# The sample path's final output projection: matmul layout, the `fs_row` fold, and the queue and waits of the `fsw` weight loads

A Trainium2 kernel in raw Bass, reviewed for correctness before it was run.

## The reference

~~~python
import jax, jax.numpy as jnp
from jax import lax
import numpy as np
D_MODEL = 1024
BATCH = 1
SEQ = 1024
DEPTH = 2
DEC_BATCH = 8
DEC_SEQ = 1
PAST_LEN = 512
PAGE_SIZE = 128
N_A_LAYERS = DEPTH // 2
N_B_LAYERS = DEPTH - N_A_LAYERS
CHUNK = 128
CM_EXPAND = 2
CM_WIDTH = CM_EXPAND * D_MODEL
CM_GROUPS = 8
CM_GROUP_DIM = CM_WIDTH // CM_GROUPS
FA_HEAD_DIM = 64
FA_HEADS = D_MODEL // FA_HEAD_DIM
FA_WIDTH = FA_HEADS * FA_HEAD_DIM
Q_BLOCK = 128
DEEPNORM_ALPHA = (2.0 * DEPTH) ** 0.25
DEEPNORM_BETA = (8.0 * DEPTH) ** -0.25
FORGET_BIAS_INIT = 2.0
LN_EPS = 1e-5
kernel_name = 'hybrid_gmlp_fox_yoco_step'
def layer_norm(x, g, b):
    xf = x.astype(jnp.float32)
    mu = jnp.mean(xf, axis=-1, keepdims=True)
    var = jnp.mean(jnp.square(xf - mu), axis=-1, keepdims=True)
    y = (xf - mu) * lax.rsqrt(var + LN_EPS) * g.astype(jnp.float32) + b.astype(jnp.float32)
    return y.astype(x.dtype)
def ada_modulation(c, w_ada, b_ada):
    m = (jax.nn.silu(c) @ w_ada + b_ada)[:, None, :]
    return m[..., :D_MODEL], m[..., D_MODEL:2 * D_MODEL], m[..., 2 * D_MODEL:]
def spatial_gate(vn, w_s, b_s):
    rows = vn.shape[1]
    causal = jnp.tril(jnp.ones((rows, rows), dtype=bool))
    w = jnp.where(causal[None], w_s[:, :rows, :rows], 0.0)
    return jnp.einsum('gts,nsgd->ntgd', w, vn) + b_s[:, :rows].T[None, :, :, None]
def chunk_mlp_mixer(h, w_in, b_in, ln_v_g, ln_v_b, w_s, b_s, w_out, b_out):
    n, s, _ = h.shape
    p = h @ w_in + b_in
    u = jax.nn.gelu(p[..., :CM_WIDTH])
    v = jax.nn.gelu(p[..., CM_WIDTH:2 * CM_WIDTH])
    z = p[..., 2 * CM_WIDTH:]
    vn = layer_norm(v, ln_v_g, ln_v_b)
    rows = min(s, CHUNK)
    sg = spatial_gate(vn.reshape(n * (s // rows), rows, CM_GROUPS, CM_GROUP_DIM), w_s, b_s)
    y = (u * sg.reshape(n, s, CM_WIDTH) * jax.nn.silu(z)) @ w_out + b_out
    return y, vn
def shared_kv(xs, kv_w, kv_b):
    n, s, _ = xs.shape
    p = xs @ kv_w + kv_b
    k = p[..., :FA_WIDTH].reshape(n, s, FA_HEADS, FA_HEAD_DIM)
    v = p[..., FA_WIDTH:2 * FA_WIDTH].reshape(n, s, FA_HEADS, FA_HEAD_DIM)
    logf = jax.nn.log_sigmoid(p[..., 2 * FA_WIDTH:].astype(jnp.float32))
    return k, v, logf
def forget_attend(q, c_q, q_pos, k, v, c_k, k_pos):
    logits = jnp.einsum('nqhd,nkhd->nhqk', q, k).astype(jnp.float32) * (FA_HEAD_DIM ** -0.5)
    decay = jnp.swapaxes(c_q, 1, 2)[..., :, None] - jnp.swapaxes(c_k, 1, 2)[..., None, :]
    causal = k_pos[None, :] <= q_pos[:, None]
    logits = jnp.where(causal, logits + decay, -jnp.inf)
    p = jax.nn.softmax(logits, axis=-1)
    return jnp.einsum('nhqk,nkhd->nqhd', p.astype(v.dtype), v)
def forgetting_attention_mixer(h, k, v, c_k, c_q, q_pos, k_pos, w_in, b_in, w_out, b_out):
    n, s, _ = h.shape
    p = h @ w_in + b_in
    q = p[..., :FA_WIDTH].reshape(n, s, FA_HEADS, FA_HEAD_DIM)
    z = p[..., FA_WIDTH:]
    blk = Q_BLOCK if s % Q_BLOCK == 0 else s
    nb = s // blk
    qb = jnp.swapaxes(q.reshape(n, nb, blk, FA_HEADS, FA_HEAD_DIM), 0, 1)
    cb = jnp.swapaxes(c_q.reshape(n, nb, blk, FA_HEADS), 0, 1)
    pb = q_pos.reshape(nb, blk)
    o = lax.map(lambda a: forget_attend(a[0], a[1], a[2], k, v, c_k, k_pos), (qb, cb, pb))
    o = jnp.swapaxes(o, 0, 1).reshape(n, s, FA_WIDTH)
    return (o * jax.nn.silu(z)) @ w_out + b_out
def setup_inputs(seed: int = 0) -> dict:
    key = jax.random.key(seed)
    ks = jax.random.split(key, 32)
    f32 = jnp.float32
    def nrm(k, shape, scale):
        return scale * jax.random.normal(k, shape, f32)
    n_pages = PAST_LEN // PAGE_SIZE
    n_used = DEC_BATCH * n_pages
    n_phys = n_used + n_used // 4
    x_prompt = nrm(ks[0], (BATCH, SEQ, D_MODEL), 1.0)
    x_sample = nrm(ks[1], (DEC_BATCH, DEC_SEQ, D_MODEL), 1.0)
    c_prompt = nrm(ks[2], (BATCH, D_MODEL), 1.0)
    c_sample = nrm(ks[3], (DEC_BATCH, D_MODEL), 1.0)
    cache_k = nrm(ks[4], (n_phys, PAGE_SIZE, FA_HEADS, FA_HEAD_DIM), 1.0)
    cache_v = nrm(ks[5], (n_phys, PAGE_SIZE, FA_HEADS, FA_HEAD_DIM), 1.0)
    cache_logf = jax.nn.log_sigmoid(FORGET_BIAS_INIT + jax.random.normal(ks[6], (n_phys, PAGE_SIZE, FA_HEADS), f32))
    page_table = jax.random.permutation(ks[7], n_phys)[:n_used].reshape(DEC_BATCH, n_pages).astype(jnp.int32)
    w_ada = nrm(ks[8], (DEPTH, D_MODEL, 3 * D_MODEL), 0.1 * D_MODEL ** -0.5)
    b_ada = nrm(ks[9], (DEPTH, 3 * D_MODEL), 0.02)
    ln_g = 1.0 + nrm(ks[10], (DEPTH, D_MODEL), 0.02)
    ln_b = nrm(ks[11], (DEPTH, D_MODEL), 0.02)
    cm_w_in = nrm(ks[12], (N_A_LAYERS, D_MODEL, 3 * CM_WIDTH), D_MODEL ** -0.5)
    cm_b_in = nrm(ks[13], (N_A_LAYERS, 3 * CM_WIDTH), 0.02)
    cm_ln_v_g = 1.0 + nrm(ks[14], (N_A_LAYERS, CM_WIDTH), 0.02)
    cm_ln_v_b = nrm(ks[15], (N_A_LAYERS, CM_WIDTH), 0.02)
    cm_w_s = nrm(ks[16], (N_A_LAYERS, CM_GROUPS, CHUNK, CHUNK), CHUNK ** -0.5)
    cm_b_s = 1.0 + nrm(ks[17], (N_A_LAYERS, CM_GROUPS, CHUNK), 0.02)
    cm_w_out = nrm(ks[18], (N_A_LAYERS, CM_WIDTH, D_MODEL), DEEPNORM_BETA * CM_WIDTH ** -0.5)
    cm_b_out = nrm(ks[19], (N_A_LAYERS, D_MODEL), 0.02)
    kv_w = nrm(ks[20], (D_MODEL, 2 * FA_WIDTH + FA_HEADS), D_MODEL ** -0.5)
    kv_b = nrm(ks[21], (2 * FA_WIDTH + FA_HEADS,), 0.02).at[2 * FA_WIDTH:].add(FORGET_BIAS_INIT)
    fa_w_in = nrm(ks[22], (N_B_LAYERS, D_MODEL, 2 * FA_WIDTH), D_MODEL ** -0.5)
    fa_b_in = nrm(ks[23], (N_B_LAYERS, 2 * FA_WIDTH), 0.02)
    fa_w_out = nrm(ks[24], (N_B_LAYERS, FA_WIDTH, D_MODEL), DEEPNORM_BETA * FA_WIDTH ** -0.5)
    fa_b_out = nrm(ks[25], (N_B_LAYERS, D_MODEL), 0.02)
    return {'x_prompt': x_prompt, 'x_sample': x_sample, 'c_prompt': c_prompt, 'c_sample': c_sample,
            'cache_k': cache_k, 'cache_v': cache_v, 'cache_logf': cache_logf, 'page_table': page_table,
            'w_ada': w_ada, 'b_ada': b_ada, 'ln_g': ln_g, 'ln_b': ln_b,
            'cm_w_in': cm_w_in, 'cm_b_in': cm_b_in, 'cm_ln_v_g': cm_ln_v_g, 'cm_ln_v_b': cm_ln_v_b,
            'cm_w_s': cm_w_s, 'cm_b_s': cm_b_s, 'cm_w_out': cm_w_out, 'cm_b_out': cm_b_out,
            'kv_w': kv_w, 'kv_b': kv_b,
            'fa_w_in': fa_w_in, 'fa_b_in': fa_b_in, 'fa_w_out': fa_w_out, 'fa_b_out': fa_b_out}
def reference(x_prompt, x_sample, c_prompt, c_sample, cache_k, cache_v, cache_logf, page_table,
              w_ada, b_ada, ln_g, ln_b,
              cm_w_in, cm_b_in, cm_ln_v_g, cm_ln_v_b, cm_w_s, cm_b_s, cm_w_out, cm_b_out,
              kv_w, kv_b, fa_w_in, fa_b_in, fa_w_out, fa_b_out):
    def run_trunk(x, c, past):
        n, s, _ = x.shape
        pos0 = 0 if past is None else past[0].shape[1]
        q_pos = pos0 + jnp.arange(s, dtype=jnp.int32)
        k_pos = jnp.arange(pos0 + s, dtype=jnp.int32)
        chunk_rows = []
        new_rows = None
        shared = None
        for layer in range(DEPTH):
            if layer == N_A_LAYERS:
                k_new, v_new, logf_new = shared_kv(x, kv_w, kv_b)
                new_rows = (k_new, v_new, logf_new)
                if past is None:
                    k_all, v_all, logf_all = k_new, v_new, logf_new
                else:
                    k_all = jnp.concatenate([past[0], k_new], axis=1)
                    v_all = jnp.concatenate([past[1], v_new], axis=1)
                    logf_all = jnp.concatenate([past[2].astype(jnp.float32), logf_new], axis=1)
                shared = (k_all, v_all, jnp.cumsum(logf_all, axis=1))
            shift, scale, gate = ada_modulation(c, w_ada[layer], b_ada[layer])
            h = x * (1.0 + scale) + shift
            if layer < N_A_LAYERS:
                f, vn = chunk_mlp_mixer(h, cm_w_in[layer], cm_b_in[layer], cm_ln_v_g[layer], cm_ln_v_b[layer],
                                        cm_w_s[layer], cm_b_s[layer], cm_w_out[layer], cm_b_out[layer])
                chunk_rows.append(vn)
            else:
                j = layer - N_A_LAYERS
                k_all, v_all, c_all = shared
                f = forgetting_attention_mixer(h, k_all, v_all, c_all, c_all[:, pos0:], q_pos, k_pos,
                                               fa_w_in[j], fa_b_in[j], fa_w_out[j], fa_b_out[j])
            x = layer_norm(DEEPNORM_ALPHA * x + (1.0 + gate) * f, ln_g[layer], ln_b[layer])
        return x, new_rows, chunk_rows
    y_prompt, rows_p, _ = run_trunk(x_prompt, c_prompt, None)
    k_prompt, v_prompt, logf_prompt = rows_p
    db = page_table.shape[0]
    k_past = cache_k[page_table].reshape(db, -1, FA_HEADS, FA_HEAD_DIM)
    v_past = cache_v[page_table].reshape(db, -1, FA_HEADS, FA_HEAD_DIM)
    logf_past = cache_logf[page_table].reshape(db, -1, FA_HEADS)
    y_sample, rows_s, chunk_rows_s = run_trunk(x_sample, c_sample, (k_past, v_past, logf_past))
    k_sample, v_sample, logf_sample = rows_s
    chunk_v_sample = jnp.stack(chunk_rows_s)
    return (y_prompt, y_sample, k_prompt, v_prompt, logf_prompt, k_sample, v_sample, logf_sample, chunk_v_sample)
_drawn_inputs = setup_inputs
def setup_inputs(seed=0):
    import zlib
    import numpy as np
    out = dict(_drawn_inputs(seed))
    spreads = {}
    factors = {'cache_logf': 3.112,
     'cm_ln_v_g': 2.754,
     'cm_ln_v_b': 2.75,
     'cm_b_s': 8.0,
     'cm_b_out': 3.965,
     'fa_b_in': 8.0,
     'fa_b_out': 3.978}
    for name, (base, spread) in spreads.items():
        noise = np.random.default_rng([zlib.crc32(name.encode()), seed]).standard_normal(out[name].shape)
        drawn = base * np.exp(spread * noise) if base else spread * noise
        out[name] = __import__('jax').numpy.asarray(drawn.astype(out[name].dtype))
    for name, factor in factors.items():
        out[name] = (out[name] * factor).astype(out[name].dtype)
    return out
~~~

## The kernel before

This version passed the check below.

Parts that the change does not touch are left out, as marked.

~~~python
from contextlib import ExitStack
import concourse.bass as bass
from concourse import mybir
F32 = mybir.dt.float32
F32R = mybir.dt.float32r
BF16 = mybir.dt.bfloat16
I32 = mybir.dt.int32
ACT = mybir.ActivationFunctionType
ALU = mybir.AluOpType
AX = mybir.AxisListType
P = 128
D = 1024
KB = D // P
T = 1024
TT = T // P
NS = 8
TA = T + NS
TH = TA // 3
W = 2 * D
WB = W // P
H = 16
HD = 64
NP = 4
PAST = NP * P
HALF = 512
ALPHA = 4.0 ** 0.25
EPS = 1e-5
SCALE = HD ** -0.5
MASKED = -1e30
U_V, U_ZU, U_OUT, U_F, U_B, U_FA = 0, WB, 3 * WB, 5 * WB, 5 * WB + 1, 5 * WB + 1 + 4 * KB
U_FS = U_FA + KB
U_AGAIN = 4 * WB
TE = 5 * P
COLS = {}
# ... lines 35 to 39 left out
N_COLS = _n
# ... lines 41 to 46 left out
def trunk(nc, units, w_ada0, w_ada, c_t, x_t, cols_d, ws_t, bs_row, ln_rows, table, cache_k, cache_v, cache_f,
          y_out, ys_out, k_out, v_out, f_out, kqv_s_out, vn_out):
    ctx = ExitStack()
    with ctx:
        sems = {}
        def S(name):
            if name not in sems:
                sems[name] = ctx.enter_context(nc.semaphore(name))
            return sems[name]
        BASE = 16512
        R1 = BASE
        R2 = R1 + 2 * KB * TA * 4
        RW = R2 + WB * TA * 4
        R3 = RW + 6 * 4096
        RC = R3 + 45216
# ... lines 62 to 81 left out
        V = at("V", [P, WB, TT, P], F32, R2 + 512)
# ... lines 83 to 109 left out
        KA = at("KA", [P, 2, T], F32R, R1 + 32768)
        QA = at("QA", [P, 2, T], F32R, R1 + 40960)
        KX = at("KX", [P, 2, T], F32R, R1 + 49152)
# ... lines 113 to 121 left out
        ckb = at("ckb", [P, 2, T], F32, R3 + 36864)
        fp = at("fp", [H, TA], F32, R3)
        fe = at("fe", [H, TA], F32, R3 + 20480)
        f_ones = at("f_ones", [H, T], F32, R3 + 28672)
        fc = at("fc", [H, T], F32, R3 + 12288)
        y2_hi = at("y2_hi", [P, KB, T], F32R, R1 + 32768)
        y2_lo = at("y2_lo", [P, KB, T], F32R, R2 + 32768)
        r2T = at("r2T", [P, KB, T], F32, R1)
        pages = at("pages", [P, 4, NP, D], F32, R2)
        qtok1 = at("qtok1", [NS, D], F32, R2 + 32768)
        xb2 = at("xb2", [P, 2, T], F32, R3)
        g_row = at("g_row", [P, D], F32, R3 + 12288)
        b_row = at("b_row", [P, D], F32, R3 + 36864)
        fg2 = at("fg2", [P, 2, HALF], F32, R3 + 16384)
        PZ = at("PZ", [P, NP, NS, 2 * H], F32, R1 + 32768)
        xh2 = at("xh2", [P, 2, D], F32, R1 + 49152)
        yo = at("yo", [P, 2, D], F32, R1 + 57344)
        qbs = [at("qb0", [P, D], F32, R3 + 36864), at("qb1", [P, D], F32, R3 + 12288)]
        qtok = at("qtok", [NS, D], F32, R3 + 20480)
        mask8 = at("mask8", [NS, NS, H], F32, R2 + 65536)
        omask = at("omask", [P, D], F32, R3 + 20480)
        ktok = at("ktok", [NS, D], F32, R3 + 24576)
        vtok = at("vtok", [NS, D], F32, R3 + 28672)
        qk_new = at("qk_new", [NS, D], F32, R3 + 32768)
        scol = at("scol", [P, NP, NS, H], F32, R3 + 43008)
        fpg = at("fpg", [P, NP, NS, H], F32, R3 + 40960)
        fsw = at("fsw", [P, KB, KB, P], F32, RW)
        fs_row = at("fs_row", [NS, D], F32, R3 + 24576)
        cd = at("cd", [P, PAST + 1], F32, R3 + 32768)
        Ld = at("Ld", [P, PAST + 1], F32, R3 + 8192)
        cols = const("cols", [P, N_COLS])
        ident = const("ident", [P, P])
        identb = const("identb", [P, P], BF16)
        ones = const("ones", [P, P])
        maskb = const("maskb", [P, P], BF16)
        ccol = const("ccol", [P, H, TT])
        mT = const("mT", [P, 48, 9])
        one_p = const("one_p", [P, KB])
        xS = const("xS", [P, KB, NS])
        rc = at("rc", [P, HALF], F32, const_end[0])
        zth = at("zth", [P, HALF], F32, const_end[0])
        vS = const("vS", [P, WB, NS])
        vnS = const("vnS", [P, WB, NS])
        sq = const("sq", [P, WB, NS])
        sgS = const("sgS", [P, WB, NS])
        rS = const("rS", [P, KB, NS])
        x1S = const("x1S", [P, KB, 9])
        hS = const("hS", [P, KB, 9])
        kqvzS = const("kqvzS", [P, 4, KB, 9])
        red = const("red", [P, NS])
        mean = const("mean", [P, NS])
        rsd = const("rsd", [P, NS])
        mv = const("mv", [P, TT, 2])
        vr = const("vr", [P, TT])
        vnm = const("vnm", [P, TT])
# ... lines 177 to 189 left out
        samp = const("samp", [P, P])
        fold4 = const("fold4", [P, 9])
        maskp = const("maskp", [P, NS])
        ex = at("ex", [NS, 2, NS, H], F32, R3 + 10272)
# ... lines 194 to 197 left out
        dn = const("dn", [P, 4])
        oS = at("oS", [P, KB, NS], F32, R3 + 12032)
        ptab = const("ptab", [1, NS * NP], I32)
        def col(name, i=None):
# ... lines 202 to 210 left out
        ps = [ctx.enter_context(nc.psum_tensor(f"bank{i}{i + 1}", [P, 2, 512], F32)) for i in (0, 2, 4, 6)]
        def bank(b):
            return ps[b // 2][:, b % 2, :]
        SUMS = {1: 3, 2: 3, 3: 4}
        def pair(n):
            return ps[n][:, :, :].rearrange("p a b -> p (a b)")
        KIND = (0, 2, 1, 3)
        FOLD_AT = (5, 3, 2, 2)
# ... lines 219 to 225 left out
        def columns(t):
            return slice(t * P, (t + 1) * P)
        def ln_pair(t, n0):
            return 1 if n0 == 0 else t % 2
# ... lines 230 to 233 left out
        FORWARD_AT = {0: 0, 2: 1, 5: 2, 8: 3, 11: 4}
        BACK_AT = {2: 0, 5: 1, 8: 2, 11: 3, 14: 4}
# ... lines 236 to 241 left out
        scr_x = nc.dram_tensor("scr_x", [KB, P, T], F32, kind="Internal").ap()
        scr_c = nc.dram_tensor("scr_c", [H, T], F32, kind="Internal").ap()
        scr_q = nc.dram_tensor("scr_q", [NS, D], F32, kind="Internal").ap()
        block = ctx.enter_context(nc.Block())
        @block.sync
        def _(sp):
            def fetch(u, slot):
                sp.dma_start(raw[:, slot, :, :], units[u - WB if isinstance(u, int) and u >= U_AGAIN else u, :, :, :]).then_inc(S(f"raw_in{slot}"), 16)
            sp.dma_start(cT[:, :, :], c_t).then_inc(S("c_in"), 16)
            sp.dma_start(cols[:, :], cols_d).then_inc(S("c_in"), 16)
# ... lines 252 to 266 left out
            def load(u, slot, i=None):
                wait(sp, S("lo_ready"), u - 1)
                fetch(u, slot)
            with sp.Fori(0, WB // 2 - 1) as i:
# ... lines 271 to 298 left out
            def load_b(j, q):
# ... lines 300 to 302 left out
                if isinstance(j, int) and 4 * j + q == 0:
                    sp.wait_ge(S("lo_ready"), U_F)
                settle(sp, S("settled"))
                fetch(U_B + 4 * j + KIND[q] if isinstance(j, int) else U_B - WB + 4 * j + KIND[q], (q + 1) % 2)
# ... lines 307 to 312 left out
                                     KA[(1 - a) * HD:(2 - a) * HD, h, :].bitcast(F32)).then_inc(S("kx_in"), 16)
            for m in range(6):
                load_b(m // 4, m % 4)
            with sp.Fori(0, KB - 2) as j:
                load_swapped(j)
                for m in range(6, 10):
                    load_b(j + m // 4, m % 4)
            load_swapped(KB - 2)
            for q in (2, 3):
                load_b(KB - 1, q)
            sp.wait_ge(S("mm"), 12 * KB - 5)
            load(U_FA, U_FA % 2)
            sp.wait_ge(S("mm"), 12 * KB - 2)
            load(U_FA + 1, (U_FA + 1) % 2)
            load_swapped(KB - 1)
            sp.wait_ge(S("v_hl"), KB)
            sp.wait_ge(S("pv_done"), 24 * KB)
            sp.wait_ge(S("scr_x_out0"), 16 * TT // 2)
            sp.wait_ge(S("scr_x_out1"), 16 * TT // 2)
            for b in range(KB):
                if b >= 2:
                    load(U_FA + b, (U_FA + b) % 2)
                    sp.wait_ge(S("r2_ready"), 2 * b - 2)
                sp.dma_start(xb2[:, b % 2, :], scr_x[b, :, :]).then_inc(S(f"xb2_in{b % 2}"), 16)
            sp.wait_ge(S("pages_used"), NS)
            sp.dma_start(g_row[:, :], ln_rows[0:1, :].broadcast_to([P, D])).then_inc(S("rows_in"), 16)
            sp.dma_start(b_row[:, :], ln_rows[1:2, :].broadcast_to([P, D])).then_inc(S("rows_in"), 16)
            sp.wait_ge(S("r2_ready"), 2 * KB)
            sp.wait_ge(S("lo_ready"), U_FS)
            sp.wait_ge(S("fa_mm"), 2 * KB)
            for b in range(KB):
                sp.dma_start(fsw[:, b, :, :], units[U_FA - WB + b, :, :, :]).then_inc(S("fsw_in"), 16)
            for t in range(TT):
                sp.wait_ge(S("yo_ready"), t + 1)
                sp.dma_start(y_out[t * P:(t + 1) * P, :], yo[:, t % 2, :]).then_inc(S(f"y_out{t % 2}"), 16)
            sp.wait_ge(S("y_out0"), 16 * TT // 2)
            sp.wait_ge(S("y_out1"), 16 * TT // 2)
            sp.wait_ge(S("ys_ready"), 1)
            sp.dma_start(ys_out, rS[:, :, :]).then_inc(S("ys_out"), 16)
            sp.wait_ge(S("ys_out"), 16)
        @block.gpsimd
        def _(pool):
            g = nc.gpsimd
            g.memset(ident[:, :], 1.0).then_inc(S("pc"), 1)
            g.memset(ones[:, :], 1.0).then_inc(S("pc"), 1)
            g.memset(maskb[:, :], MASKED).then_inc(S("pc"), 1)
            g.memset(identb[:, :], 1.0).then_inc(S("pc"), 1)
            g.memset(maskp[:, :], 1.0).then_inc(S("pc"), 1)
            pool.wait_ge(S("pc"), 5)
            for m in (ident, identb):
                g.affine_select(out=m[:, :], in_=m[:, :], compare_op=ALU.is_equal, fill=0.0, base=0,
                                pattern=[[-1, P]], channel_multiplier=1).then_inc(S("pc"), 1)
            g.affine_select(out=maskb[:, :], in_=maskb[:, :], compare_op=ALU.is_gt, fill=0.0, base=0,
                            pattern=[[-1, P]], channel_multiplier=1).then_inc(S("pc"), 1)
            g.affine_select(out=maskp[:, :], in_=maskp[:, :], compare_op=ALU.is_ge, fill=0.0, base=0,
                            pattern=[[-H, NS]], channel_multiplier=1).then_inc(S("pc"), 1)
            pool.wait_ge(S("pc"), 9)
            g.affine_select(out=maskp[:, :], in_=maskp[:, :], compare_op=ALU.is_ge, fill=0.0, base=H - 1,
                            pattern=[[H, NS]], channel_multiplier=-1).then_inc(S("pc"), 1)
# ... lines 372 to 491 left out
            pool.wait_ge(S("scr_q"), 16)
            pool.wait_ge(S("zs_done"), 4 * KB)
            pool.wait_ge(S("v_out"), 16 * KB)
            pool.wait_ge(S("k_out"), 16 * KB)
            pool.wait_ge(S("vt_done"), KB)
            p_low(KB - 1, 0)
            pool.wait_ge(S("nl_ready"), 16 * KB)
            load_q(0, 0)
            load_q(1, 1)
            for c in range(1, 12):
                p_low(KB - 1, c)
            load_f(0)
            load_f(1)
            with pool.Fori(1, NS // 2) as i:
                for s in range(2):
                    load_q(2 * i + s, s)
                    pool.wait_ge(S("pages_used"), 2 * i + s - 1)
                    load_set(cache_k, 2 * i + s, s)
                    load_f(2 * i + s)
            for b in range(NS):
                if b < 2:
                    pool.wait_ge(S("pages_used"), NS - 1 + b)
                elif b == 2:
                    pool.wait_ge(S("fa_mm"), 2 * KB)
                elif b >= 4:
                    pool.wait_ge(S("pages_used"), NS + b - 3)
                load_values(b, b % 4)
            for name, n in (("vn_out", 16), ("k_out", 16 * KB), ("v_out", 16 * KB), ("kqv_s_out", 16)):
                pool.wait_ge(S(name), n)
        @block.scalar
        def _(act):
            A = nc.scalar.activation
            def hi(u, slot, n, free="hl_used", value=None):
                act.wait_ge(S(f"raw_in{slot}"), 16 * n)
                wait(act, S(free), u - 1 if value is None else value)
                A(w_hi[:, slot, :, :], raw[:, slot, :, :], ACT.Copy).then_inc(S("hi_ready"), 1)
            act.wait_ge(S("c_in"), 32)
            A(thc[:, :, :], cT[:, :, :], ACT.Tanh, scale=0.5).then_inc(S("start_act"), 1)
            def m9_out(n):
                act.wait_ge(S("ada0_mm"), n + 1)
                A(m9[:, n % 2, :], bank(6 + n % 2), ACT.Copy).then_inc(S("m9_ready"), 1)
            for half in range(2):
                m9_out(2 * half)
                if half == 0:
                    hi(0, 0, 1)
                m9_out(2 * half + 1)
                for k in range(4 * half, 4 * half + 4):
                    act.wait_ge(S("hf_ready"), k + 1)
                    A(h_hi[:, k, 0:T], tmps[k % 2][:, 0:T], ACT.Copy).then_inc(S("h_hi_ready"), 1)
                    if k == 4 * half:
                        act.wait_ge(S("hs_ready"), half + 1)
                        A(h_hi[:, k:k + 4, T:TA], hsf[:, k:k + 4, :], ACT.Copy).then_inc(S("start_act"), 1)
                    if k == 1:
                        hi(1, 1, 1, value=0)
            def gelu_v(j, s):
# ... lines 547 to 678 left out
            def evac(j, q, half):
                kind = KIND[q]
                src = bank((q + half + 1) % 2)
                cs = slice(half * HALF, half * HALF + HALF)
                act.wait_ge(S("mm"), 12 * j + 3 * q + half + 2)
                if q == 0:
# ... lines 685 to 711 left out
            def kq_high(j, n):
# ... lines 713 to 716 left out
                for h in range(2):
                    rows = slice(h * HD, (h + 1) * HD)
                    A(tile[rows, h, :], src[rows, :], ACT.Copy).then_inc(S("kq_hi"), 1)
            def v_hi(j):
                act.wait_ge(S("vt_done"), j + 1)
# ... lines 722 to 806 left out
            for b in range(KB):
# ... lines 808 to 810 left out
                for half in range(2):
                    n = 2 * b + half
                    act.wait_ge(S("fa_mm"), n + 1)
                    wait(act, S("r2_ready"), n - 1)
                    A(fg2[:, half, :], bank(half), ACT.Identity, bias=gb[:, b:b + 1], scale=g1[:, b:b + 1])\
                        .then_inc(S("fg2_ready"), 1)
# ... lines 817 to 825 left out
        def _(dve):
# ... lines 827 to 832 left out
            def lo(u, slot):
                dve.wait_ge(S("hi_ready"), u + 1)
                v.tensor_tensor(w_lo[:, slot, :, :], raw[:, slot, :, :], w_hi[:, slot, :, :].bitcast(F32), ALU.subtract)\
                    .then_inc(S("lo_ready"), 1)
            def lo_scaled(u, slot):
                dve.wait_ge(S("hi_ready"), u + 1)
                v.tensor_tensor(w_lo[:, slot, :, :], w_sc[:, slot, :, :], w_hi[:, slot, :, :].bitcast(F32), ALU.subtract)\
                    .then_inc(S("lo_ready"), 1)
            dve.wait_ge(S("c_in"), 32)
            dve.wait_ge(S("start_act"), 1)
# ... lines 843 to 847 left out
            link(v.tensor_tensor(fold4[:, :], fold4[:, :], ident[:, 64:73], ALU.add))
            v.tensor_tensor(fold4[:, :], fold4[:, :], ident[:, 96:105], ALU.add).then_inc(S("sc_ready"), 1)
            v.tensor_scalar(hbz[:, :], cols[:, COLS["b_in"][0] + 2 * WB:COLS["b_in"][0] + 3 * WB], 0.5, None, ALU.mult)
            def first_modulations(half):
# ... lines 852 to 1140 left out
            EARLY = 8
# ... lines 1142 to 1222 left out
            def phase(j, more):
# ... lines 1224 to 1299 left out
                if more:
                    kq_low(j + 1, 0)
                    z_evac(j + 1, 1)
                    kq_low(j + 1, 1)
            phase(0, True)
            with dve.Fori(1, KB - 1) as j:
                phase(j, True)
            phase(KB - 1, False)
            gate_o(KB - 1, 1)
# ... lines 1309 to 1334 left out
            for b in range(KB):
                if b + 1 < KB:
                    lo(U_FA + b + 1, (U_FA + b + 1) % 2)
                for half in range(2):
                    n = 2 * b + half
# ... lines 1340 to 1342 left out
                    v.scalar_tensor_tensor(r2T[:, b, half * HALF:(half + 1) * HALF], xb2[:, b % 2, half * HALF:(half + 1) * HALF],
                                           ALPHA, fg2[:, half, :], ALU.mult, ALU.add).then_inc(S("r2_ready"), 1)
                    for m in range(2 if n in (0, 1, 2, 3, 4, 5, 6, 8, 10) else 1 if n < 15 else 0):
                        score(taken)
# ... lines 1347 to 1358 left out
            link(v.scalar_tensor_tensor(Ld[:, 0:PAST], bank(5), SCALE, cd[:, 0:PAST], ALU.mult, ALU.subtract))
            v.tensor_reduce(dn[:, 0:1], Ld[:, :], AX.X, ALU.max, negate=True).then_inc(S("d_step"), 1)
            dve.wait_ge(S("d_exp"), 1)
            link(v.reciprocal(dn[:, 1:2], dn[:, 1:2]))
# ... lines 1363 to 1366 left out
            for b in range(NS):
                v.tensor_copy(PZ[:, :, b, (b % 2) * H:(b % 2 + 1) * H], bank(4).rearrange("p (a b) -> p a b", b=P)[:, :, b * H:(b + 1) * H])
            v.tensor_copy(pd[:, :], bank(5)[0:NS, 0:P]).then_inc(S("d_step"), 1)
            link(v.tensor_reduce(hm[:, :], ident[:, :].rearrange("p (b h) -> p h b", h=H), AX.X, ALU.add))
            dve.wait_ge(S("zs_th"), 1)
            link(v.scalar_tensor_tensor(sq[:, 0:KB, :], sq[:, 0:KB, :], 1.0, kqvzS[:, 3, :, 0:NS], ALU.add, ALU.mult))
            dve.wait_ge(S("rows_in"), 32)
            def finish(t):
                dve.wait_ge(S("ln_hat"), TT + t + 1)
                v.tensor_tensor(xh2[:, t % 2, :], xh2[:, t % 2, :], g_row[:, :], ALU.mult).then_inc(S("ln2_mul"), 1)
                dve.wait_ge(S("ln2_mul"), t + 1)
                if t >= 2:
                    dve.wait_ge(S(f"y_out{t % 2}"), 16 * (t // 2))
                v.tensor_tensor(yo[:, t % 2, :], xh2[:, t % 2, :], b_row[:, :], ALU.add).then_inc(S("yo_ready"), 1)
            for t in range(TT):
                layer_norm_stats(t, TT)
                if t >= 1:
                    finish(t - 1)
            finish(TT - 1)
            dve.wait_ge(S("pages_used"), 2 * NS)
            v.tensor_tensor(omask[:, :].rearrange("p (h d) -> p h d", d=HD), pair(3).rearrange("p (h d) -> p h d", d=HD),
                            wide(hm[:, :], HD), ALU.mult).then_inc(S("d_step"), 1)
            dve.wait_ge(S("d_o"), 1)
            v.scalar_tensor_tensor(oS[:, :, :], bank(4)[:, 0:KB * NS].rearrange("p (a b) -> p a b", b=NS), 0.5,
                                   sq[:, 0:KB, :], ALU.mult, ALU.mult).then_inc(S("d_step"), 1)
            for h in range(2):
                dve.wait_ge(S("fs_used"), h + 1)
                v.tensor_copy(fs_row[:, h * 512:(h + 1) * 512], bank(6 + h)[0:NS, :]).then_inc(S("fs_row"), 1)
            dve.wait_ge(S("fs_used"), 3)
            link(v.tensor_tensor(rS[:, :, :], bank(5)[:, 0:KB * NS].rearrange("p (a b) -> p a b", b=NS),
                                 wide(col("fa_b_out"), NS), ALU.add))
            residual_s(x1S[:, :, 0:NS])
            sample_norm(3, rS[:, :, :], KB, "ln_g", KB, "ln_b", rS[:, :, :]).then_inc(S("ys_ready"), 1)
        @block.tensor
        def _(pe):
            mm = nc.tensor.matmul
            def three(out, lhs_hi, lhs_lo, rhs_hi, rhs_lo, first, last):
                mm(out, lhs_lo, rhs_hi, start=first, stop=False)
                mm(out, lhs_hi, rhs_lo, start=False, stop=False)
                return mm(out, lhs_hi, rhs_hi, start=False, stop=last)
            def first_ada(n, g):
                pe.wait_ge(S(f"ada_in{g}"), 32)
                for k in range(KB):
                    rows = slice(32 * (k % 4), 32 * (k % 4) + 32)
                    last = mm(bank(6 + n % 2)[rows, :], sc_pad[:, k, :], ada_first[:, g, k, :], start=k < 4, stop=k >= 4)
                last.then_inc(S("ada0_mm"), 1)
            def turn_first(n):
                pe.wait_ge(S("m9_ready"), n + 1)
                for a in range(4):
                    last = mm(bank(6 + n % 2)[:, 9 * a:9 * a + 9], m9[:, n % 2, a * P:(a + 1) * P], fold4[:, :], start=True, stop=True)
                last.then_inc(S("m_fold"), 1)
            def v_step(j, k):
                if k == 0:
                    pe.wait_ge(S("lo_ready"), j + 1)
                pe.wait_ge(S("h_ready"), k + 1)
                for t in range(3):
# ... lines 1423 to 1451 left out
            for h in range(2):
                last = mm(ps[3][:, h, :], ones[:, :], wsT[:, 4 * h:4 * h + 4, :], start=True, stop=True)
            last.then_inc(S("rs_mm"), 1)
            def block_a(u, slot, s):
                pe.wait_ge(S("lo_ready"), u + 1)
                for k in range(KB):
                    for t in range(3):
# ... lines 1459 to 1461 left out
            def transpose_v(j, s):
                pe.wait_ge(S("v_act"), j + 1)
                wait(pe, S("v_stored"), j)
                for t in range(TT):
                    last = nc.tensor.transpose(pair(3)[:, t * P:(t + 1) * P], tmps[s][:, t * P:(t + 1) * P], ident[:, :])
                last.then_inc(S("v_tr"), 1)
            def block_v(j, s):
# ... lines 1469 to 1482 left out
            def sample_sums(n):
                for i in range(2):
                    pe.wait_ge(S("s_sum"), 2 * n - 1 + i)
                    mm(bank(SUMS[n])[:, 0:NS], ones[:, :], red[:, :], start=True, stop=True).then_inc(S("s_mm"), 1)
            def turn_ada(out, n):
                pe.wait_ge(S("ada_ev"), n)
                for a in range(2):
                    last = mm(out[:, 9 * a:9 * a + 9], m9u[:, a, :], fold4[:, :], start=True, stop=True)
                return last
            def modulations(j, a):
                pe.wait_ge(S(f"ada_ring_in{a}"), 16 * j + 16)
                for k in range(KB):
                    rows = slice(32 * (k % 4), 32 * (k % 4) + 32)
                    last = mm(bank(4 + a)[rows, TH:TH + P], sc_pad[:, k, :], ada_ring[:, a, k, :], start=k < 4, stop=k >= 4)
                last.then_inc(S("ada_used"), 1)
            def block_zu(j):
# ... lines 1499 to 1511 left out
                for t in range(TT):
                    rhs = wsT[:, g, :] if g is not None else wsT[:, bass.ds(block_zu.g, 1), :].rearrange("p a c -> p (a c)")
                    last = mm(pair(3)[:, t * P:(t + 1) * P], vcur[:, t, :], rhs, start=True, stop=True)
                last.then_inc(S("spatial_done"), 1)
                if not isinstance(j, int) or j:
# ... lines 1517 to 1529 left out
            def ln_forward(t, src, n0):
# ... lines 1531 to 1533 left out
                for k in range(KB):
                    last = nc.tensor.transpose(pair(ln_pair(t, n0))[:, k * P:(k + 1) * P], src[:, k, t * P:(t + 1) * P], ident[:, :])
                last.then_inc(S("ln_tr"), 1)
            def ln_backward(t):
                pe.wait_ge(S("ln_hat"), t + 1)
                wait(pe, S("x1f_ready"), t - 1)
                for k in range(KB):
                    last = nc.tensor.transpose(pair(2 + t % 2)[:, k * P:(k + 1) * P], xhat[:, k, columns(t % 2)], ident[:, :])
                last.then_inc(S("ln1_back"), 1)
            def unit_out(bb, s):
                u = U_OUT + 2 * bb + s
                pe.wait_ge(S("lo_ready"), u + 1)
                for k in range(s * KB, (s + 1) * KB):
                    if bb == 0:
# ... lines 1548 to 1569 left out
            def sample_rows(out, slot, src):
                for k in range(KB):
                    rows = slice(32 * (k % 4), 32 * (k % 4) + 9)
                    last = mm(out[rows, :], src[:, k, :], raw[:, slot, k, :], start=k < 4, stop=k >= 4)
                return last
            def token_step(out, slot, half, k):
# ... lines 1576 to 1578 left out
            ln_forward(5, rT, 0)
            pe.wait_ge(S("lo_ready"), U_F + 1)
            pe.wait_ge(S("x1_ready"), TT // 2)
            for k in range(KB // 2):
# ... lines 1583 to 1597 left out
            def step(j, q, n):
                slot = (U_B + q) % 2
                half, k = divmod(n, KB)
                if n == 0:
                    wait(pe, *((S("zs_done"), 4 * j - 3) if q == 0 else (S("ev_h"), 6 * j + 2 * q - 1)))
                    pe.wait_ge(S("lo_ready"), U_B + 4 * j + q + 1)
                    last = sample_rows(bank(q % 2)[:, 0:P], slot, hS if q >= 2 else x1S)
                    last.then_inc(S("mm"), 1)
                    wait(pe, *((S("zs_done"), 4 * j - 1) if q == 0 else (S("ev_h"), 6 * j + 2 * q)))
                if n == FOLD_AT[q]:
                    pe.wait_ge(S("samp_ready"), 4 * j + q + 1)
                    mm(bank(q % 2)[:, P:P + 9], samp[:, :], fold4[:, :], start=True, stop=True).then_inc(S("samp_fold"), 1)
                if n == KB:
                    pe.wait_ge(S("ev_s"), 4 * j + q + 1)
# ... lines 1612 to 1620 left out
            def peak(j, qt):
# ... lines 1622 to 1629 left out
                for h in range(2):
# ... lines 1631 to 1635 left out
                    for k in range(0, (qt + 1) * P, HALF):
                        ks = slice(k, min(k + HALF, (qt + 1) * P))
                        mm(out[:, ks], QA[:, h, qs], KA[:, h, ks], start=True, stop=ks.stop < (qt + 1) * P)
                    mm(out[:, qs], maskb[:, :], identb[:, :], start=False, stop=True).then_inc(S("m_done"), 1)
            def spread(j, half):
                pe.wait_ge(S("nr_ready"), 2 * j + half + 1)
# ... lines 1642 to 1649 left out
            def scores(j, c):
                half, kt, off, slot, diag = chunk(c)
                ks, qs = slice(kt * P, (kt + 1) * P), slice(half * HALF + off, half * HALF + HALF)
                if c == 0:
                    pe.wait_ge(S("kx_in"), 64 * j + 64)
# ... lines 1655 to 1661 left out
                for h in range(2):
                    out = ps[1 + slot][:, h, off:HALF]
                    mm(out, KA[:, h, ks], QA[:, h, qs], start=True, stop=False)
                    last = mm(out, KX[:, h, ks], QA[:, h, qs], start=False, stop=True)
                    last.then_inc(S("s_done"), 1)
            def values(j, c):
# ... lines 1668 to 1683 left out
            def turn(q, n):
                for c in range(KB):
                    last = mm(pair(n)[0:NS, c * P:(c + 1) * P], kqvzS[:, q, c, 0:NS], ident[:, :], start=True, stop=True)
                last.then_inc(S("tok_mm"), 1)
            for q in range(4):
# ... lines 1689 to 1692 left out
                if q == 0:
                    pe.wait_ge(S("f_step"), 4)
                    for t in range(TT):
                        last = nc.tensor.transpose(bank(6)[:, t * H:(t + 1) * H], fc[:, t * P:(t + 1) * P], ident[0:H, 0:H])
                    last.then_inc(S("cc_mm"), 1)
                if q == 1:
                    pe.wait_ge(S("v_sides"), 2)
                    transpose_vt(0)
            def phase(j, more):
# ... lines 1702 to 1763 left out
                if more:
                    transpose_vt(j + 1)
            phase(0, True)
            with pe.Fori(1, KB - 1) as j:
                phase(j, True)
            phase(KB - 1, False)
            for b in range(KB):
                slot = (U_FA + b) % 2
                pe.wait_ge(S("lo_ready"), U_FA + b + 1)
                for half in range(2):
                    cs = slice(half * HALF, half * HALF + HALF)
                    wait(pe, S("fg2_ready"), 2 * b + half - 1)
                    for k in range(KB):
                        if b == 0 and half == 0:
                            pe.wait_ge(S("y2_split"), k + 1)
                        last = three(bank(half), w_hi[:, slot, k, :], w_lo[:, slot, k, :],
                                     y2_hi[:, (k + 6) % KB, cs], y2_lo[:, k, cs], k == 0, k == KB - 1)
                    last.then_inc(S("fa_mm"), 1)
                if b == 4:
                    turn(1, 2)
                    turn(0, 3)
                if b == 5:
                    pe.wait_ge(S("tok_ready"), 3)
                    turn(2, 2)
                    mm(bank(6)[0:NS, 0:H], fS[:, :], ident[0:H, 0:H], start=True, stop=True).then_inc(S("tok_mm"), 1)
                if b == 6:
                    pe.wait_ge(S("tok_ready"), 4)
                    pe.wait_ge(S("fpg_in"), 16 * NP * NS)
                    for p in range(NP):
                        last = nc.tensor.transpose(bank(4)[:, p * P:(p + 1) * P], fpg[:, p, :, :].rearrange("p b h -> p (b h)"), ident[:, :])
                    last.then_inc(S("d_tr"), 1)
                    pe.wait_ge(S("sn_ready"), 1)
                    for c in range(2):
                        last = mm(bank(6)[:, c:c + 1], ex[:, c, :, :].rearrange("p b h -> p (b h)"), ones[0:NS, 0:1],
                                  start=True, stop=True)
                    last.then_inc(S("d_new"), 1)
            pe.wait_ge(S("pages_used"), NS)
            for p in range(NP):
                last = nc.tensor.transpose(bank(5)[:, p * P:(p + 1) * P], scol[:, p, :, :].rearrange("p b h -> p (b h)"), ident[:, :])
            last.then_inc(S("d_tr"), 1)
            pe.wait_ge(S("r2_ready"), 2 * KB)
            pe.wait_ge(S("fg2_ready"), 2 * KB)
            ln_forward(0, r2T, TT)
            ln_forward(1, r2T, TT)
            pe.wait_ge(S("d_step"), 2)
            for p in range(NP):
                nc.tensor.transpose(bank(4)[:, p * P:(p + 1) * P], Ld[:, p * P:(p + 1) * P], ident[:, :])
            mm(bank(5)[0:NS, 0:P], pdx[:, :], ident[:, :], start=True, stop=True).then_inc(S("d_tr"), 1)
            pe.wait_ge(S("d_step"), 3)
            for h in range(2):
                mm(bank(6 + h), pd[:, :], vtok[:, h * 512:(h + 1) * 512], start=True, stop=False)
            for n in range(NS):
                s, (odd, p) = n % 4, divmod(n, NP)
                pe.wait_ge(S(f"pages_in{s}"), 16 * NP * (n // 4 + (5 if s < 2 else 1)))
                for h in range(2):
                    for g in range(4):
                        rows = slice(2 * H * g, 2 * H * (g + 1))
                        last = mm(bank(6 + h)[rows, :], PZ[:, p, 2 * g + odd, :], pages[:, s, g, h * 512:(h + 1) * 512],
                                  start=False, stop=n == NS - 1)
                last.then_inc(S("pages_used"), 1)
                if n + 2 < TT:
                    ln_forward(n + 2, r2T, TT)
            pe.wait_ge(S("d_step"), 4)
            for c in range(KB):
                last = mm(bank(4)[:, c * NS:(c + 1) * NS], omask[:, c * P:(c + 1) * P], maskp[:, :], start=True, stop=True)
            last.then_inc(S("d_o"), 1)
            pe.wait_ge(S("d_step"), 5)
            pe.wait_ge(S("fsw_in"), 16 * KB)
            for h in range(2):
                for k in range(KB):
                    last = mm(bank(6 + h)[0:NS, :], oS[:, k, :], fsw[:, 4 * h:4 * h + 4, k, :], start=(k == 0), stop=(k == KB - 1))
                last.then_inc(S("fs_used"), 1)
            for h in range(2):
                pe.wait_ge(S("fs_row"), h + 1)
                for b in range(4 * h, 4 * h + 4):
                    last = mm(bank(5)[:, b * NS:(b + 1) * NS], fs_row[:, b * P:(b + 1) * P], ident[0:NS, 0:NS], start=True, stop=True)
            last.then_inc(S("fs_used"), 1)
            sample_sums(3)
def kernel(**inputs):
    import numpy as np
    import concourse.bacc as bacc
    from concourse.bass_utils import run_bass_kernel_spmd as run
    x = {k: np.asarray(a) for k, a in inputs.items()}
    def blocks(w):
        k, n = w.shape
        return w.reshape(k // D, KB, P, n // P, P).transpose(3, 0, 2, 1, 4)
    w_in = blocks(x["cm_w_in"][0])[:, 0]
    kv = x["kv_w"]
    w_f = np.concatenate([kv[:, 2 * D:], np.zeros((D, P - H), kv.dtype)], axis=1)
    fa = blocks(x["fa_w_in"][0])[:, 0]
    kvb = blocks(kv[:, :2 * D])[:, 0]
    w_out = blocks(x["cm_w_out"][0])
    units = np.concatenate([
        w_in[WB:2 * WB],
        np.stack([w_in[2 * WB:], w_in[:WB]], axis=1).reshape(2 * WB, P, KB, P),
        w_out.reshape(2 * KB, P, KB, P),
        blocks(w_f)[:, 0],
        np.stack([kvb[:KB], fa[:KB], kvb[KB:], fa[KB:]], axis=1).reshape(4 * KB, P, KB, P),
        blocks(x["fa_w_out"][0])[:, 0],
    ])
    ada = np.concatenate([blocks(w)[:, 0] for w in x["w_ada"]])
    def feature(v):
        return np.ascontiguousarray(v).reshape(-1, P).T
# ... lines 1867 to 1878 left out
    arrays = {
        "units": units,
        "w_ada0": x["w_ada"][0, :, :2 * D].reshape(KB, P, 4, 512).transpose(1, 2, 0, 3),
        "w_ada": ada[16:],
# ... lines 1883 to 1896 left out
    args = [nc.dram_tensor(k, a.shape, mybir.dt.from_np(a.dtype), kind="ExternalInput").ap() for k, a in arrays.items()]
    args += [nc.dram_tensor(k, s, F32, kind="ExternalOutput").ap() for k, s in outs.items()]
    trunk(nc, *args)
    r = run(nc, [arrays], core_ids=[0]).results[0]
    def rows(a):
        return np.ascontiguousarray(a.transpose(2, 0, 1)).reshape(1, T, H, HD)
    def decode(a):
        return np.ascontiguousarray(a.transpose(2, 1, 0)).reshape(NS, 1, -1)
    s = r["kqv_s_out"]
    return (r["y_out"].reshape(1, T, D), decode(r["ys_out"]), rows(r["k_out"]), rows(r["v_out"]),
            np.ascontiguousarray(r["f_out"][:, :T].T).reshape(1, T, H),
            decode(s[:, 0, :, :NS]).reshape(NS, 1, H, HD), decode(s[:, 2, :, :NS]).reshape(NS, 1, H, HD),
# ... lines 1909 to 1911 left out
~~~

## The change

The decode output projection is spread over the four 32-column groups of the PE array. Each k block accumulates into the partitions starting at `32 * (k % 4)`, and the four partial sums are added by the matmul that already turns the rows back into columns, now with `fold4`. The eight `fsw` weight loads move from the SP queue to the Pool queue, behind the last value pages. The first half of the projection then starts once the first four weight blocks are in, instead of waiting for all eight.

~~~diff
--- before.py
+++ after.py
@@ -145,9 +145,9 @@
         qk_new = at("qk_new", [NS, D], F32, R3 + 32768)
         scol = at("scol", [P, NP, NS, H], F32, R3 + 43008)
         fpg = at("fpg", [P, NP, NS, H], F32, R3 + 40960)
         fsw = at("fsw", [P, KB, KB, P], F32, RW)
-        fs_row = at("fs_row", [NS, D], F32, R3 + 24576)
+        fs_row = at("fs_row", [P, D], F32, R3 + 24576)
         cd = at("cd", [P, PAST + 1], F32, R3 + 32768)
         Ld = at("Ld", [P, PAST + 1], F32, R3 + 8192)
         cols = const("cols", [P, N_COLS])
         ident = const("ident", [P, P])
@@ -336,13 +336,8 @@
                 sp.dma_start(xb2[:, b % 2, :], scr_x[b, :, :]).then_inc(S(f"xb2_in{b % 2}"), 16)
             sp.wait_ge(S("pages_used"), NS)
             sp.dma_start(g_row[:, :], ln_rows[0:1, :].broadcast_to([P, D])).then_inc(S("rows_in"), 16)
             sp.dma_start(b_row[:, :], ln_rows[1:2, :].broadcast_to([P, D])).then_inc(S("rows_in"), 16)
-            sp.wait_ge(S("r2_ready"), 2 * KB)
-            sp.wait_ge(S("lo_ready"), U_FS)
-            sp.wait_ge(S("fa_mm"), 2 * KB)
-            for b in range(KB):
-                sp.dma_start(fsw[:, b, :, :], units[U_FA - WB + b, :, :, :]).then_inc(S("fsw_in"), 16)
             for t in range(TT):
                 sp.wait_ge(S("yo_ready"), t + 1)
                 sp.dma_start(y_out[t * P:(t + 1) * P, :], yo[:, t % 2, :]).then_inc(S(f"y_out{t % 2}"), 16)
             sp.wait_ge(S("y_out0"), 16 * TT // 2)
@@ -515,8 +510,12 @@
                     pool.wait_ge(S("fa_mm"), 2 * KB)
                 elif b >= 4:
                     pool.wait_ge(S("pages_used"), NS + b - 3)
                 load_values(b, b % 4)
+            pool.wait_ge(S("r2_ready"), 2 * KB)
+            pool.wait_ge(S("lo_ready"), U_FS)
+            for b in range(KB):
+                pool.dma_start(fsw[:, b, :, :], units[U_FA - WB + b, :, :, :]).then_inc(S("fsw_in"), 16)
             for name, n in (("vn_out", 16), ("k_out", 16 * KB), ("v_out", 16 * KB), ("kqv_s_out", 16)):
                 pool.wait_ge(S(name), n)
         @block.scalar
         def _(act):
@@ -1390,9 +1389,9 @@
             v.scalar_tensor_tensor(oS[:, :, :], bank(4)[:, 0:KB * NS].rearrange("p (a b) -> p a b", b=NS), 0.5,
                                    sq[:, 0:KB, :], ALU.mult, ALU.mult).then_inc(S("d_step"), 1)
             for h in range(2):
                 dve.wait_ge(S("fs_used"), h + 1)
-                v.tensor_copy(fs_row[:, h * 512:(h + 1) * 512], bank(6 + h)[0:NS, :]).then_inc(S("fs_row"), 1)
+                v.tensor_copy(fs_row[:, h * 512:(h + 1) * 512], bank(6 + h)).then_inc(S("fs_row"), 1)
             dve.wait_ge(S("fs_used"), 3)
             link(v.tensor_tensor(rS[:, :, :], bank(5)[:, 0:KB * NS].rearrange("p (a b) -> p a b", b=NS),
                                  wide(col("fa_b_out"), NS), ALU.add))
             residual_s(x1S[:, :, 0:NS])
@@ -1827,17 +1826,18 @@
             for c in range(KB):
                 last = mm(bank(4)[:, c * NS:(c + 1) * NS], omask[:, c * P:(c + 1) * P], maskp[:, :], start=True, stop=True)
             last.then_inc(S("d_o"), 1)
             pe.wait_ge(S("d_step"), 5)
-            pe.wait_ge(S("fsw_in"), 16 * KB)
             for h in range(2):
+                pe.wait_ge(S("fsw_in"), 16 * 4 * (h + 1))
                 for k in range(KB):
-                    last = mm(bank(6 + h)[0:NS, :], oS[:, k, :], fsw[:, 4 * h:4 * h + 4, k, :], start=(k == 0), stop=(k == KB - 1))
+                    rows = slice(32 * (k % 4), 32 * (k % 4) + NS)
+                    last = mm(bank(6 + h)[rows, :], oS[:, k, :], fsw[:, 4 * h:4 * h + 4, k, :], start=k < 4, stop=k >= 4)
                 last.then_inc(S("fs_used"), 1)
             for h in range(2):
                 pe.wait_ge(S("fs_row"), h + 1)
                 for b in range(4 * h, 4 * h + 4):
-                    last = mm(bank(5)[:, b * NS:(b + 1) * NS], fs_row[:, b * P:(b + 1) * P], ident[0:NS, 0:NS], start=True, stop=True)
+                    last = mm(bank(5)[:, b * NS:(b + 1) * NS], fs_row[:, b * P:(b + 1) * P], fold4[:, 0:NS], start=True, stop=True)
             last.then_inc(S("fs_used"), 1)
             sample_sums(3)
 def kernel(**inputs):
     import numpy as np
~~~

## The check

The check is the build for the chip, then a run in the instruction-level simulator with its race detector on. The run must end, and the outputs must be finite and agree with the reference within bounds. The ways it can end:

A. it passes
B. a data race: two accesses to the same memory (SBUF, PSUM or DRAM) that nothing orders, a PSUM bank conflict among them
C. a semaphore race: a wait that different increments can meet, or an increment or clear that is not ordered with a wait and can change what the wait sees
D. deadlock or hang: instructions wait on each other for ever, whether the build finds the cycle, the simulator stops, or the run times out
E. NaN or inf turns up in an output or on the way
F. wrong values: finite, but they differ from the reference by more than the check allows
G. a read of memory that was never written or still holds another tile's data, or an access out of bounds
H. the build refuses the kernel: no space, an operand or instruction that the hardware rules do not allow, or a check of the builder such as low-precision accumulation
I. the chip stops the program with an error

## The review, before the run

**`fsw` memory.** `fsw` covers RW to RW + 32768, which is the six 4096-byte weight slots plus R3 to R3 + 8192 (`xb2`). `Ld` starts exactly at R3 + 8192, so it is clear. Before overwriting, Pool waits on `r2_ready` 2*KB (the `xb2` reads) and `lo_ready` U_FS (the `raw` reads). It has already passed `fa_mm` 2*KB at `b == 2` of the value loop, which covers the `w_hi` and `w_lo` reads. The three conditions that SP used to wait for are therefore all kept. Safe.

**Deadlock.** Pool's last page wait is `NS + b - 3` = 12 at b = 7. PE reaches 12 after value set n = 3, which needs only earlier loads. PE meets `fsw_in` only after its value loop and `d_step` 5, so no cycle forms. SP no longer blocks on those three conditions before `y_out`, and `yo_ready` still guards each store. Safe.

**`fsw_in` counts.** Eight DMAs are issued back to back with nothing between them: `pool.dma_start(fsw[:, b, :, :], ...).then_inc(S("fsw_in"), 16)`. The total is 128. The old code waited for 16 * KB = 128, which only the completion of all eight can give. The new code waits for `16 * 4 * (h + 1)`, so 64 at h = 0 and 128 at h = 1.

The second wait is sound. The first is not tied to blocks 0 to 3. Any 64 of the 128 increments meet it, for example 15 from each of blocks 0 to 3 and 4 from block 4. The Trainium skill's DMA page (DMA: Bandwidth & Descriptors) says that a transfer's engines post their increments independently. It adds that two in-flight DMAs sharing a semaphore can satisfy a wait before the earlier one has landed. Issuing them from one queue does not order their completions.

PE would then read `fsw[:, 0:4, k, :]` while one of those blocks may still be arriving. Nothing else orders that read with the load. Every comparable visible transfer splits its semaphore by slot (`raw_in{slot}`, `xb2_in{b % 2}`, `pages_in{s}`, `y_out{t % 2}`) or waits for the full count (`c_in`, `rows_in`, `fpg_in`). This is the one visible partial wait on a group in flight.

**PSUM accumulation.** `start=k < 4` opens one group in each quadrant and k = 4..7 adds to it. The zero region is bank by quadrant, so the four groups do not clear each other. `sample_rows` already uses this pattern with 9 rows, and `first_ada` uses it with 512 columns. Output starts at 0, 32, 64 and 96 are legal column tiles.

**Unwritten rows.** `tensor_copy(..., bank(6 + h))` now reads all 128 partitions, while the projection writes only 8 per quadrant. The other rows hold the value sums: the `pd` matmul wrote the full bank with `start=True`, and the page matmuls added to 32 rows per group. They are initialised and finite. `fold4[:, 0:NS]` is zero on those rows, so they contribute nothing.

**Bank order.** `omask` reads `pair(3)` before the `d_step` increment that PE needs before it reuses banks 6 and 7. DVE copies bank 6 after `fs_used` 1 while PE fills bank 7, which is a different bank. The final matmul of each half carries the increment, and PE finishes in order. Safe.

**`fs_row`.** It now occupies R3 + 24576 to 28672 on all partitions, between `omask` and `vtok`. `ktok`, which shares the start, is consumed long before. Tiles in the omitted lines might overlap, but attention has ended by then. The `fs_row` semaphore still counts 1 and 2 for the two halves.

**Fold and numerics.** Output `[m, n]` sums `fs_row[p, bP + m]` over p = n, 32 + n, 64 + n and 96 + n, which is the whole sum over k. All operands are F32, so only the addition order changes.

The place deserving the least trust is `pe.wait_ge(S("fsw_in"), 16 * 4 * (h + 1))` at h = 0. A pass would require the race detector to accept DMAs from one queue as completing in order.

Chances: A 21%, B 10%, C 62%, D 2%, E 1%, F 1%, G 2%, H 1%, I 0%.

Forecast: C.

## The result

The version failed with a semaphore race.

~~~text
SemaphoreRace: PE (I-10775) waits for semaphore $178 fsw_in >= 64, which can be met by Pool (I-2058) (incremented it to 16), Pool (I-2059) (incremented it to 32), Pool (I-2060) (incremented it to 48), Pool (I-2061) (incremented it to 64) and also by Pool (I-2062) (incremented it to 80), Pool (I-2063) (incremented it to 96), Pool (I-2064) (incremented it to 112), Pool (I-2065) (incremented it to 128): on hardware the wait may pass after either.
~~~

## The repair

A later version passed the same check. Against the failing version:

~~~diff
--- before.py
+++ after.py
@@ -508,19 +508,19 @@
                     pool.wait_ge(S("pages_used"), NS - 1 + b)
                 elif b == 2:
                     pool.wait_ge(S("fa_mm"), 2 * KB)
                 elif b >= 4:
                     pool.wait_ge(S("pages_used"), NS + b - 3)
                 load_values(b, b % 4)
             pool.wait_ge(S("r2_ready"), 2 * KB)
             pool.wait_ge(S("lo_ready"), U_FS)
             for b in range(KB):
-                pool.dma_start(fsw[:, b, :, :], units[U_FA - WB + b, :, :, :]).then_inc(S("fsw_in"), 16)
+                pool.dma_start(fsw[:, b, :, :], units[U_FA - WB + b, :, :, :]).then_inc(S(f"fsw_in{b // 4}"), 16)
             for name, n in (("vn_out", 16), ("k_out", 16 * KB), ("v_out", 16 * KB), ("kqv_s_out", 16)):
                 pool.wait_ge(S(name), n)
         @block.scalar
         def _(act):
             A = nc.scalar.activation
             def hi(u, slot, n, free="hl_used", value=None):
                 act.wait_ge(S(f"raw_in{slot}"), 16 * n)
                 wait(act, S(free), u - 1 if value is None else value)
                 A(w_hi[:, slot, :, :], raw[:, slot, :, :], ACT.Copy).then_inc(S("hi_ready"), 1)
@@ -1822,19 +1822,19 @@
                 last.then_inc(S("pages_used"), 1)
                 if n + 2 < TT:
                     ln_forward(n + 2, r2T, TT)
             pe.wait_ge(S("d_step"), 4)
             for c in range(KB):
                 last = mm(bank(4)[:, c * NS:(c + 1) * NS], omask[:, c * P:(c + 1) * P], maskp[:, :], start=True, stop=True)
             last.then_inc(S("d_o"), 1)
             pe.wait_ge(S("d_step"), 5)
             for h in range(2):
-                pe.wait_ge(S("fsw_in"), 16 * 4 * (h + 1))
+                pe.wait_ge(S(f"fsw_in{h}"), 16 * 4)
                 for k in range(KB):
                     rows = slice(32 * (k % 4), 32 * (k % 4) + NS)
                     last = mm(bank(6 + h)[rows, :], oS[:, k, :], fsw[:, 4 * h:4 * h + 4, k, :], start=k < 4, stop=k >= 4)
                 last.then_inc(S("fs_used"), 1)
             for h in range(2):
                 pe.wait_ge(S("fs_row"), h + 1)
                 for b in range(4 * h, 4 * h + 4):
                     last = mm(bank(5)[:, b * NS:(b + 1) * NS], fs_row[:, b * P:(b + 1) * P], fold4[:, 0:NS], start=True, stop=True)
             last.then_inc(S("fs_used"), 1)
~~~

## Why

**The lines at fault.** The Pool loop issues eight weight loads that all raise one semaphore: `pool.dma_start(fsw[:, b, :, :], units[U_FA - WB + b, :, :, :]).then_inc(S("fsw_in"), 16)`. Nothing in that loop waits between one load and the next, so all eight can be in flight together. On PE the change replaced the single wait for `16 * KB` with `pe.wait_ge(S("fsw_in"), 16 * 4 * (h + 1))`, which is 64 at h = 0 and 128 at h = 1.

**How the message comes about.** The loop runs for b = 0 to 7, and the tool lists eight Pool instructions in a row, with counts from 16 to 128. I-2058 to I-2061 are therefore blocks 0 to 3, and I-2062 to I-2065 are blocks 4 to 7. The wait for 64 is meant to be met by the first four. No edge makes block 4 start after PE has passed that wait, so increments of blocks 4 to 7 can also be among those that bring the count to 64. The tool says exactly this: the wait "can be met by" the first four "and also by" the last four.

The arithmetic with sixteen engines, each adding one per load, shows the harm. Suppose twelve engines have finished blocks 0 to 4 and four engines have finished only block 0. The count is 12 * 5 + 4 * 1 = 64. PE goes on, while the shares that those four engines owe to blocks 1, 2 and 3 have not landed. The h = 0 matmuls read `fsw[:, 4 * h:4 * h + 4, k, :]`, which is blocks 0 to 3.

The wait for 128 is not named. The eight loads add 128 in all, so only the completion of every one of them meets it. The version before the change had eight unordered loads on one semaphore as well, but its only wait was for all 128, and it passed.

**The repair.** Two lines change. The increment goes to `S(f"fsw_in{b // 4}")`, so blocks 0 to 3 raise `fsw_in0` by 64 and blocks 4 to 7 raise `fsw_in1` by 64. PE waits with `pe.wait_ge(S(f"fsw_in{h}"), 16 * 4)`, which is the full count of its own group. Loads inside a group may still finish in any order, but 64 can only mean that all four have landed. This cures the fault and keeps the early start of the first half.

The repaired version keeps everything else: the loads on the Pool queue, the matmuls spread over four column groups, the full-height `fs_row` copy and the `fold4[:, 0:NS]` fold. It passed, so none of these needed changing.

Going back to one wait for `16 * KB` before the h loop should also be sound, at the cost of the early start (not run).

**What is not settled.** The run stopped on the ordering fault. No output of the failing version is shown, so it is unknown whether its values would have been wrong in any particular run.

## On a chip

Yes, it could do harm: PE could multiply by bytes of `fsw` that had not yet landed and give a wrong `ys_out` with no error, in runs where the loads are still in flight when PE arrives. This rests on the Trainium skill's page "DMA: Bandwidth & Descriptors", which reports stale data on trn2 when two DMAs in flight share one semaphore. How often PE would arrive early enough in this kernel is not shown.

## The review in hindsight

The review forecast C and named the faulty wait. The deciding step was to set the total against each threshold: "The total is 128", then "The second wait is sound. The first is not tied to blocks 0 to 3." It did not let the shared queue stand in for an order of completion. It also compared the wait with visible transfers that split the semaphore by slot or wait for the full count.

One phrase is too wide: "Any 64 of the 128 increments meet it". By the same skill page, an engine's semaphore write lands only after that engine's earlier writes, so not every mixture can occur. The example given, 15 from each of blocks 0 to 3 and 4 from block 4, can occur: one engine has posted nothing while four others are a block ahead. The conclusion is unaffected.

The places it closed as safe (the fold, the unwritten rows, the bank order and the guards on `fsw`) stayed unchanged in the repaired version, which passed.

## What to carry to other kernels

When one wait for the full count of a group of DMAs is split into earlier partial waits, add up every increment that can have been issued by the time of each wait, whether landed or still in flight. Where nothing makes the later transfers wait for the earlier ones, a threshold below that total does not say which transfers have landed, even when all were issued in order from one queue. Give each subset that is waited for on its own a semaphore of its own, and wait for that subset's full count.
